# A change to a kernel

A Trainium2 kernel in raw Bass. Each change is traced through the code before it is run; then its result is given, and at the end why.

## The inputs

From the reference program:

~~~python
D_MODEL = 1024
BATCH = 1
SEQ = 512
DEPTH = 1
MEM_LEN = 256
HEAD_DIM = 64
A_HEADS = 8
A_KV_HEADS = 2
A_HALF_WIN = 128
B_HEADS = 8
B_BRANCHES = ((128, 1), (512, 4), (2048, 16))
MIX_WIDTH = (A_HEADS + B_HEADS) * HEAD_DIM
IN_SIZES = (A_HEADS * HEAD_DIM, A_KV_HEADS * HEAD_DIM, A_KV_HEADS * HEAD_DIM,
            B_HEADS * HEAD_DIM, B_HEADS * HEAD_DIM, B_HEADS * HEAD_DIM)
N_BUCKETS = 32
MAX_DISTANCE = 1024
X_HEADS = 4
X_HEAD_DIM = D_MODEL // X_HEADS
N_GROUPS = 4
EXPERTS_PER_GROUP = 8
TOP_K = 2
D_EXPERT = 512
ALPHA = (2.0 * DEPTH) ** 0.25
BETA = (8.0 * DEPTH) ** -0.25
LN_EPS = 1e-5
NEG = -1e30
kernel_name = "hybrid_dilated_window_moe_encoder"
~~~

The reference program's inputs, by name, type and shape:

~~~text
x: float32 [1, 512, 1024]
mem: float32 [1, 256, 1024]
ln_in_g: float32 [1024]
ln_in_b: float32 [1024]
w_in: float32 [1, 1024, 2304]
rel_bias: float32 [32, 16]
sink_a: float32 [1, 8]
norm_a_g: float32 [1, 512]
norm_b_g: float32 [1, 512]
w_out: float32 [1, 1024, 1024]
ln1_g: float32 [1, 1024]
ln1_b: float32 [1, 1024]
xq: float32 [1, 1024, 1024]
xkv: float32 [1, 1024, 2048]
xo: float32 [1, 1024, 1024]
ln2_g: float32 [1, 1024]
ln2_b: float32 [1, 1024]
w_group: float32 [1, 1024, 4]
b_group: float32 [1, 4]
w_router: float32 [1, 1024, 32]
b_router: float32 [1, 32]
w_gate: float32 [1, 4, 8, 1024, 512]
w_up: float32 [1, 4, 8, 1024, 512]
w_down: float32 [1, 4, 8, 512, 1024]
ln3_g: float32 [1, 1024]
ln3_b: float32 [1, 1024]
~~~

## The kernel

This version passes the check below. Parts that the changes do not touch are left out, as marked.

~~~python
from contextlib import ExitStack
import concourse.bass as bass
from concourse import mybir
F32 = mybir.dt.float32
F32R = mybir.dt.float32r
BF16 = mybir.dt.bfloat16
I32 = mybir.dt.int32
U32 = mybir.dt.uint32
ALU = mybir.AluOpType
ACT = mybir.ActivationFunctionType
AX = mybir.AxisListType.X
P = 128
D = 1024
KC = D // P
SEQ = 512
NT = SEQ // P
MEM = 256
MT = MEM // P
HD = 64
XH, XD = 4, 256
NG, EG = 4, 8
NE = NG * EG
FE = 512
FC = FE // P
# ... lines 25 to 28 left out
HALF = 64
UNIT = 4096
LEVELS = SEQ // P
COLS = (LEVELS + 1) * NE
# ... lines 33 to 40 stand in the diff
        ("xo", 1, "DD", None), ("h2T", 4, "AD", None)]
JOBS, EVAC, BANK, _ring = {}, "", [], 0
# ... lines 43 to 48 left out
def job_of(name, i):
    return JOBS[name][i]
def evacs(engine, job):
    return sum(letter in (engine, "B") for letter in EVAC[:job + 1])
SLABS = ["xk0", "xk1", "xv0", "xv1", "qa", "kava", "qb", "kb", "vb", "wo0", "wo1", "xq0", "xq1", "xo0", "xo1"]
LAST = dict(xk0=job_of("xk", 3), xk1=job_of("xk", 7), xv0=job_of("xv", 1), xv1=job_of("xv", 3), qa=job_of("qa", 3),
            kava=job_of("va", 0), qb=job_of("qb", 3), kb=job_of("kb", 3), vb=job_of("vb", 3), wo0=job_of("mix", 3),
# ... lines 56 to 65 left out
        return list(range(NT))
    return [k for k in (tile - 1, tile, tile + 1) if 0 <= k < NT]
# ... lines 68 to 74 stand in the diff
    slab_src = {"xk0": wk(xkv, 0, 512), "xk1": wk(xkv, 512, 1024), "xv0": wk(xkv, 1024, 1536),
                "xv1": wk(xkv, 1536, 2048), "qa": wk(w_in, 0, 512), "kava": wk(w_in, 512, 768),
# ... lines 77 to 82 left out
    with ExitStack() as ctx:
        def sb(name, shape, dt=F32):
            return ctx.enter_context(nc.sbuf_tensor(name, shape, dt))
        def sem(name):
            return ctx.enter_context(nc.semaphore(name))
        PS = ctx.enter_context(nc.psum_tensor("PS", [P, 8, 512], F32))
        arena = -(-nc.sbuf_base // 32) * 32
        units = sb("units", [P, 6 * UNIT])
        R2 = sb("R2", [P, 4096])
        Q = sb("Q", [P, 9216])
# ... lines 93 to 100 left out
        aT_lo = parts("aT_lo", 5 * UNIT, UNIT)[:, :].rearrange("p (k s) -> p k s", k=KC)
# ... lines 102 to 104 left out
        H = sb("H", [P, NT, D])
        aT_hi = parts("aT_hi", 6 * UNIT, 4096)[:, :].rearrange("p (k s) -> p k s", k=KC)
        h2T = R2[:, :].rearrange("p (k s) -> p k s", k=KC)
        Y = R2[:, :].rearrange("p (t f) -> p t f", t=NT)
# ... lines 109 to 114 left out
        va = Q[:, 2560:3072].rearrange("p (t f) -> p t f", t=NT)
# ... lines 116 to 121 left out
        XKV = sb("XKV", [P, 4096])
        xkT = XKV[:, 0:2048].rearrange("p (k s) -> p k s", k=KC)
        xv = XKV[:, 2048:4096].rearrange("p (t f) -> p t f", t=MT)
# ... lines 125 to 127 left out
        XW = sb("XW", [P, 3072])
        toep_a = lambda s: XW[:, s * 3 * P:(s + 1) * 3 * P]
        onehot = XW[0:32, 0:1024]
        maskrow = XW[0:16, 1024:2048]
        biasrow = XW[0:16, 2048:3072]
        xprob = lambda h: (XW[:, 0:1024] if h % 2 == 0 else lnG[:, :]).rearrange("p (t m) -> p t m", t=NT)
        xprobT = XW[:, 1024:3072].rearrange("p (b m s) -> p b m s", b=2, m=MT)
        ident = sb("ident", [P, P])
        relb = sb("relb", [32, 16])
# ... lines 137 to 146 left out
        ssq = sb("ssq", [P, 8])
        rms = sb("rms", [P, 8])
# ... lines 149 to 161 stand in the diff
        posJ = XW[:, 0:NT * COLS].rearrange("p (t c) -> p t c", t=NT)
        rankJ = XW[:, 640:640 + NT * COLS].rearrange("p (t c) -> p t c", t=NT)
# ... lines 164 to 167 left out
        tmp = XW[:, 1584:1712].rearrange("p (t c) -> p t c", t=NT)
        first = XW[:, 1712:1840].rearrange("p (t c) -> p t c", t=NT)
        second = XW[:, 1840:1968].rearrange("p (t c) -> p t c", t=NT)
        small = XW[:, 1968:2016].rearrange("p (n t) -> p n t", t=NT)
        countJ = XW[0:1, 2048:2048 + COLS].bitcast(I32)
# ... lines 173 to 179 left out
        iota_s = sb("iota_s", [P, P], BF16)
        before = sb("before", [P, P], BF16)
# ... lines 182 to 188 stand in the diff
        mem_in = [sem(f"mem_in{t}") for t in range(MT)]
        x_in = [sem(f"x_in{t}") for t in range(NT)]
        lng_in = [sem(f"lng_in{i}") for i in range(4)]
        slab_in = [sem(f"slab_in{i}") for i in range(STAGES)]
# ... lines 193 to 196 left out
        job_done = sem("job_done")
        evac_act = sem("evac_act")
        evac_dve = sem("evac_dve")
# ... lines 200 to 202 left out
        var_ok, rstd_ok, h_ok = map(sem, ["var_ok", "rstd_ok", "h_ok"])
# ... lines 204 to 208 left out
        xpt_act, xpt_dve, xpv_done, xo_act, xo_dve = map(sem, ["xpt_act", "xpt_dve", "xpv_done", "xo_act", "xo_dve"])
        dve_chain, pool_chain, act_chain = map(sem, ["dve_chain", "pool_chain", "act_chain"])
        out_done = sem("out_done")
        router_in = sem("router_in")
# ... lines 213 to 228 stand in the diff
        def waits_evac(eng, job):
            eng.wait_ge(evac_act, evacs("A", job))
# ... lines 231 to 236 stand in the diff
            return ap.rearrange("p (t s) -> p t s", s=P)[:, :, ::-1]
        def tiles(ap):
# ... lines 239 to 253 left out
        def _(sp):
            for t in range(MT):
                sp.dma_start(memR[:, t, :], mem[0, P * t:P * t + P, :]).then_inc(mem_in[t], 16)
            def load_slab(s):
                i = SLABS.index(s)
                if i >= STAGES:
                    sp.wait_ge(job_done, LAST[SLABS[i - STAGES]] + 1)
                if s == "xq0":
                    sp.wait_ge(pv_done, 64)
                if s == "kava":
                    sp.dma_start(slab(s)[:, :, 0:256], slab_src[s]).then_inc(slab_in[i % STAGES], 16)
                elif i == 0:
                    for c in range(PIECES):
                        sp.dma_start(piece(slab(s), s, c), piece(slab_src[s], s, c)).then_inc(first_in[c], 16)
                else:
                    sp.dma_start(slab(s), slab_src[s]).then_inc(slab_in[i % STAGES], 16)
            load_slab("xk0")
            load_slab("xk1")
            for t in range(NT):
                sp.dma_start(H[:, t, :], x[0, P * t:P * t + P, :]).then_inc(x_in[t], 16)
# ... lines 274 to 288 stand in the diff
            sp.wait_ge(job_done, job_of("vb", 3) + 1)
            for q in range(8):
# ... lines 291 to 334 left out
        def _(pool):
            chain = [0]
            def link(ins):
                chain[0] += 1
                ins.then_inc(pool_chain, 1)
                pool.wait_ge(pool_chain, chain[0])
# ... lines 341 to 353 left out
            def layer_rstd(n):
                t = n % NT
                pool.wait_ge(var_ok, n + 1)
                link(nc.gpsimd.tensor_scalar(rstd[:, t:t + 1], meanvar[:, t, 1:2], EPS, None, ALU.add))
                nc.gpsimd.tensor_tensor(rstd[:, t:t + 1], rstd[:, t:t + 1], half_neg[:, 0:1], ALU.pow).then_inc(rstd_ok, 1)
            def split_lo(name):
                i = SLABS.index(name)
                for c in range(PIECES):
                    pool.wait_ge(hi_ok, PIECES * i + c + 1)
                    nc.gpsimd.tensor_tensor(piece(slab_lo(i), name, c), piece(slab(name), name, c),
                                            piece(slab_hi(i), name, c).bitcast(F32), ALU.subtract).then_inc(lo_pool, 1)
# ... lines 365 to 367 left out
            for g in range(2):
                pool.wait_ge(ssq_ok, NT * (g + 1))
# ... lines 370 to 406 stand in the diff
                        pool.wait_ge(yd_ok[s], p * 2 + (u + 1))
                    pool.sem_inc(pool_turn, 1)
                    with pool.If(now > HALF):
                        scatter(u, P)
                    with pool.Else():
                        scatter(u, HALF)
# ... lines 413 to 420 stand in the diff
        @block.scalar
        def _(act):
            act.dma_start(relb[:, :], rel_bias).then_inc(table_in, 16)
            act.dma_start(onehot, bucket_onehot).then_inc(table_in, 16)
# ... lines 425 to 434 left out
            def split_hi(name):
                i = SLABS.index(name)
                if i:
                    act.wait_ge(slab_in[i % STAGES], landings(name))
                if i >= 2:
                    act.wait_ge(job_done, LAST[SLABS[i - 2]] + 1)
                for c in range(PIECES):
                    if i == 0:
                        act.wait_ge(first_in[c], 16)
                    if name in ("wo0", "wo1"):
                        for k in range(2 * c, 2 * c + 2):
                            last = nc.scalar.activation(slab_hi(i)[:, k, :], slab(name)[:, k, :], ACT.Copy,
                                                        scale=gains[:, k:k + 1])
                    else:
                        last = nc.scalar.activation(piece(slab_hi(i), name, c), piece(slab(name), name, c), ACT.Copy)
                    last.then_inc(hi_ok, 1)
            def tile_hi(name, i, dst, backwards=False):
                job = job_of(name, i)
                act.wait_ge(job_done, job + 1)
                nc.scalar.activation(half_tile(dst, i, backwards), PS[:, BANK[job], :].rearrange("p (c s) -> p c s", c=4),
                                     ACT.Copy).then_inc(evac_act, 1)
            for i in range(4):
                tile_hi("memT", i, memT_hi)
            split_hi("xk0")
            for i in my_jobs("xk"):
# ... lines 460 to 470 stand in the diff
                    split_hi("kava")
            split_hi("qb")
            act.wait_ge(job_done, job_of("ka", 0) + 1)
# ... lines 474 to 479 left out
                job_copy(job_of("qb", i), flipped(qbT[:, i, :]), tiles(PS[:, BANK[job_of("qb", i)], :]), -HD ** -0.5)
# ... lines 481 to 537 left out
            def exps(h):
                for u in (2 * h, 2 * h + 1):
# ... lines 540 to 542 left out
                    for i in range(2):
                        nc.scalar.activation(xprob(h)[:, 2 * (u % 2) + i, :], PS[:, u % 4, 256 * i:256 * i + 256], ACT.Exp,
                                             bias=xnmax[:, 2 * u + i:2 * u + i + 1], scale=-1.0,
# ... lines 546 to 564 left out
            load_norm(2, ln2_g, ln2_b)
            act.dma_start(router_w[:, :, 0:NG], w_group[0].rearrange("(k p) n -> p k n", p=P)).then_inc(router_in, 16)
# ... lines 567 to 576 stand in the diff
            act.wait_ge(gexp_in, 2)
# ... lines 578 to 588 stand in the diff
                    def y_left(s):
                        act.wait_ge(down_done[s], p * 2 + (u + 1))
                        nc.scalar.activation(yrow(u)[HALF * s:HALF * s + HALF, 0:512], PS[0:HALF, 5 + s, :],
                                             ACT.Copy).then_inc(ya_ok[s], 1)
                    silu_of(0)
                    with act.If(n > HALF):
# ... lines 595 to 603 stand in the diff
                    with act.If(n > HALF):
                        y_left(1)
                    with act.Else():
                        act.sem_inc(ya_ok[1], 1)
# ... lines 608 to 611 left out
        def _(dve):
            chain = [0]
            def link(ins):
                chain[0] += 1
                ins.then_inc(dve_chain, 1)
                dve.wait_ge(dve_chain, chain[0])
# ... lines 618 to 633 left out
            def norm_apply(n):
                t = n % NT
                dve.wait_ge(var_ok, n + 1)
                dve.wait_ge(lng_in[n // NT], 32)
                link(nc.vector.scalar_tensor_tensor(H[:, t, :], H[:, t, :], meanvar[:, t, 0:1], lnG[:, :],
                                                    ALU.subtract, ALU.mult))
                dve.wait_ge(rstd_ok, n + 1)
                nc.vector.scalar_tensor_tensor(H[:, t, :], H[:, t, :], rstd[:, t:t + 1], lnB[:, :],
                                               ALU.mult, ALU.add).then_inc(h_ok, 1)
            def split_lo(name):
                i = SLABS.index(name)
                for c in range(PIECES):
                    dve.wait_ge(hi_ok, PIECES * i + c + 1)
                    if name in ("wo0", "wo1"):
                        for k in range(2 * c, 2 * c + 2):
                            last = nc.vector.scalar_tensor_tensor(slab_lo(i)[:, k, :], slab(name)[:, k, :], gains[:, k:k + 1],
                                                                  slab_hi(i)[:, k, :].bitcast(F32), ALU.mult, ALU.subtract)
                    else:
                        last = nc.vector.tensor_tensor(piece(slab_lo(i), name, c), piece(slab(name), name, c),
                                                       piece(slab_hi(i), name, c).bitcast(F32), ALU.subtract)
                    last.then_inc(lo_dve, 1)
            def tile_lo(name, i, hi, lo, backwards=False):
                job = job_of(name, i)
                dve.wait_ge(job_done, job + 1)
                dve.wait_ge(evac_act, evacs("A", job))
                nc.vector.tensor_tensor(half_tile(lo, i, backwards), PS[:, BANK[job], :].rearrange("p (c s) -> p c s", c=4),
                                        half_tile(hi, i, backwards).bitcast(F32), ALU.subtract).then_inc(evac_dve, 1)
# ... lines 661 to 672 stand in the diff
                    split_lo("xk1")
                if i == 3:
                    for t in range(NT):
                        norm_stats(t)
                if i == 5:
                    norm_apply(0)
# ... lines 679 to 692 stand in the diff
                    split_lo("kava")
            split_lo("qb")
            job_copy(job_of("va", 0), va.rearrange("p t f -> p (t f)"), PS[:, BANK[job_of("va", 0)], :])
            for i in my_jobs("qb"):
                job_copy(job_of("qb", i), flipped(qbT[:, i, :]), tiles(PS[:, BANK[job_of("qb", i)], :]), -HD ** -0.5)
# ... lines 698 to 707 left out
            for m in range(34):
                if m < 32:
                    for n in (2 * m, 2 * m + 1):
# ... lines 711 to 716 left out
                        if pair < 4:
                            dve.wait_ge(toep_a_in, 16)
                            bias = toep_a(head)[:, x0 - (TZ0 - P):x0 - (TZ0 - P) + w]
# ... lines 720 to 866 left out
            nc.vector.engine_nop().then_inc(chosen_ok, 1)
            tt(small[:, 4, :], small[:, 3, :], small[:, 2, :], ALU.subtract).then_inc(gexp_in, 1)
            link(stt(tmp, second, 2.0, first, ALU.mult, ALU.add))
            link(nc.vector.tensor_copy(rankJ.rearrange("p t (l e) -> p t l e", e=NE),
# ... lines 871 to 885 stand in the diff
            link(reduce(lev[:, 0:1], counts, AX, ALU.max))
            link(ts(lev[:, 1:2], lev[:, 0:1], 1.0 * P, 1.0, ALU.is_gt, ALU.add))
# ... lines 888 to 893 stand in the diff
                ts(idxf[:, 2:3], idx[:, 0:1], 0.0, 1.0 * OOB, ALU.is_equal, ALU.mult)
                ts(idxf[:, 3:4], idx[:, 0:1], 1.0 * SEQ, -1.0 * SEQ, ALU.mult, ALU.add)
                wait_for(ts(idxf[:, 1:2], idx[:, 2:3], 1.0 * P, None, ALU.mult))
# ... lines 897 to 906 stand in the diff
            link(ts(small[:, 7, :], small[:, 4, :], 1.0, None, ALU.add))
            link(nc.vector.reciprocal(small[:, 8, :], small[:, 7, :]))
            link(tt(gatew[:, :, 0], small[:, 8, :], small[:, 6, :], ALU.mult))
# ... lines 910 to 917 stand in the diff
                    seen = [0]
                    def loop_link(ins):
                        seen[0] += 1
# ... lines 921 to 926 stand in the diff
                    dve.wait_ge(idxmm_done, p * 2 + (u + 1))
# ... lines 928 to 932 left out
                    def y_right(s):
                        dve.wait_ge(down_done[s], p * 2 + (u + 1))
                        nc.vector.tensor_copy(yrow(u)[HALF * s:HALF * s + HALF, 512:1024],
                                              PS[HALF:P, 5 + s, :]).then_inc(yd_ok[s], 1)
                    gated(0)
                    with dve.If(n > HALF):
# ... lines 939 to 952 stand in the diff
                        y_right(1)
                    with dve.Else():
                        dve.sem_inc(yd_ok[1], 1)
# ... lines 956 to 967 left out
        def _(pe):
            def free(job):
                before = [j for j in range(job) if BANK[j] == BANK[job]]
                if before and EVAC[before[-1]] == "A":
                    pe.wait_ge(evac_act, evacs("A", before[-1]))
                elif before:
                    pe.wait_ge(evac_dve, evacs("D", before[-1]))
            def transposes(job, src, width=4):
                for c in range(width):
                    last = nc.tensor.transpose(PS[:, BANK[job], P * c:P * c + P], src[:, P * c:P * c + P], ident[:, :])
                last.then_inc(job_done, 1)
# ... lines 979 to 997 left out
            pe.wait_ge(ident_ok, 1)
# ... lines 999 to 1010 stand in the diff
            for c in range(PIECES):
                for i in range(4):
                    last = product(PS[:, BANK[job_of("xk", i)], 0:MEM], weight_columns("xk0", i), act_rows(memT_hi, memT_lo),
                                   "xk0", (2 * c, 2 * c + 2))
                    if c == PIECES - 1:
                        last.then_inc(job_done, 1)
            for i in range(4, 8):
                name = f"xk{i // 4}"
# ... lines 1019 to 1033 stand in the diff
                product(PS[:, BANK[job], :], weight_columns(name, c), act_rows(aT_hi, aT_lo),
                        name if c == 0 else None).then_inc(job_done, 1)
# ... lines 1036 to 1051 left out
            def scores(n):
# ... lines 1053 to 1056 left out
                rows = slice(HD * hb, HD * hb + HD)
# ... lines 1058 to 1215 left out
                    nc.tensor.matmul(PS[:, 5, NE * t:NE * t + NE], before[:, :] if s == t else ones[:, :], chosen[:, s, :],
                                     start=(s == 0), stop=(s == t))
# ... lines 1218 to 1243 stand in the diff
                            nc.tensor.matmul(PS[0:HALF, s, :], xgT(u)[:, k, slots], gate_w(u)[:, k, :],
                                             start=(k == 0), stop=(k == KC - 1))
# ... lines 1246 to 1248 left out
                    def down(s):
                        slots = slice(HALF * s, HALF * s + HALF)
                        for k in range(FC):
                            nc.tensor.matmul(PS[0:HALF, 5 + s, :], hidT(u)[:, k, slots], down_w(u)[:, k, 0:512],
                                             start=(k == 0), stop=(k == FC - 1))
                            last = nc.tensor.matmul(PS[HALF:P, 5 + s, :], hidT(u)[:, k, slots], down_w(u)[:, k, 512:1024],
                                                    start=(k == 0), stop=(k == FC - 1))
# ... lines 1256 to 1278 stand in the diff
                        if u or not first_pair(p):
                            pe.wait_ge(ya_ok[s], p * 2 + u)
                            pe.wait_ge(yd_ok[s], p * 2 + u)
# ... lines 1282 to 1289 left out
def shape_tables():
# ... lines 1291 to 1295 left out
    onehot = (np.arange(32)[:, None] == bucket[None]).astype(np.float32)
# ... lines 1297 to 1316 left out
~~~

## The check

Each version is built for the chip and then run in the instruction-level simulator with its race detector on. The run must end, and the outputs must be finite and agree with the reference within bounds. A version can fail by a data race, a semaphore race, a deadlock, NaN or inf, wrong values, a read of memory that it has not written, or a refusal by the build. The simulator fills memory that was never written with NaN and refuses most reads of bytes that still belong to an earlier tile.

## Change 1, to the kernel above

~~~diff
--- before.py
+++ after.py
@@ -33,8 +33,8 @@
 OOB = 4096
 TZW = 896
 TZ0 = 384
-PLAN = [("memT", 4, "BB", None), ("bias", 2, "DD", None), ("xk", 8, "AD", None), ("xv", 4, "AD", None),
-        ("hT", 8, "BB", None), ("qa", 4, "AD", None), ("ka", 1, "A", None), ("va", 1, "D", None), ("qb", 4, "AD", None),
+PLAN = [("memT", 4, "BB", None), ("xk", 8, "AD", None), ("bias", 2, "DD", None), ("xv", 2, "AD", None),
+        ("hT", 4, "BB", None), ("xv", 1, "A", None), ("hT", 4, "BB", None), ("xv", 1, "D", None), ("qa", 4, "AD", None), ("ka", 1, "A", None), ("va", 1, "D", None), ("qb", 4, "AD", None),
         ("kb", 4, "AD", None), ("vb", 4, "AD", None), ("yT", 4, "BB", (4, 5, 4, 5)), ("yT", 4, "BB", (6, 7, 4, 5)),
         ("mix", 7, "DD", None), ("h1T", 4, "BB", (4, 5, 6, 7)), ("mix", 1, "DD", None), ("h1T", 4, "BB", (4, 5, 6, 7)),
         ("xq", 4, "AD", None), ("xq", 4, "AD", (4, 5, 6, 7)), ("xo", 7, "DD", None), ("h2T", 4, "AD", (5, 6, 7, 5)),
@@ -68,7 +68,6 @@
 def build(nc, x, mem, ln_in_g, ln_in_b, w_in, rel_bias, sink_a, norm_a_g, norm_b_g, w_out, ln1_g, ln1_b,
           xq, xkv, xo, ln2_g, ln2_b, w_group, b_group, w_router, b_router, w_gate, w_up, w_down,
           ln3_g, ln3_b, bucket_onehot, band_mask, out):
-    h2_dram = nc.dram_tensor("h2_dram", (SEQ, D), F32, kind="Internal").ap()
     y_dram = nc.dram_tensor("y_dram", (2 * SEQ, D), F32, kind="Internal").ap()
     bias_dram = nc.dram_tensor("bias_dram", (16, 1024), F32, kind="Internal").ap()
     wk = lambda w, a, b: w[0, :, a:b].rearrange("(k p) n -> p k n", p=P)
@@ -149,13 +148,18 @@
         xnmax = sb("xnmax", [P, 16])
         xrsum = sb("xrsum", [P, 16])
         xrinv = sb("xrinv", [P, 16])
-        xg = lambda u: Q[:, 1024 * u:1024 * u + 1024]
-        xgT = lambda u: Q[:, 2048 + 1024 * u:3072 + 1024 * u].rearrange("p (k s) -> p k s", k=KC)
-        hid = Q[:, 4096:4608]
-        silu = Q[:, 4608:5632].rearrange("p (b f) -> p b f", b=2)
-        hidT = lambda u: Q[:, 5632 + 512 * u:6144 + 512 * u].rearrange("p (k s) -> p k s", k=FC)
-        yrow = lambda u: Q[:, 6656 + 1024 * u:7680 + 1024 * u]
-        pick = lambda u: Q[:, 8704 + 256 * u:8960 + 256 * u].bitcast(BF16).rearrange("p (t s) -> p t s", t=NT)
+        h2_part = lambda i: (XKV[:, 2048 * i:2048 * i + 2048] if i < 2 else Q[:, 7168:9216]).bitcast(BF16).rearrange(
+            "p (t f) -> p t f", t=NT)
+        rest = Q[:, 6144:7168]
+        xg = lambda s: R2[:, 2048 + 512 * s:2560 + 512 * s]
+        silu = R2[:, 3072:4096].rearrange("p (b f) -> p b f", b=2)
+        yrow = lambda u: R2[:, 1024 * u:1024 + 1024 * u]
+        xgT = lambda u: Q[:, 1024 * u:1024 + 1024 * u].rearrange("p (k s) -> p k s", k=KC)
+        hid = Q[:, 2048:2560]
+        hidT = lambda u: Q[:, 2560 + 512 * u:3072 + 512 * u].rearrange("p (k s) -> p k s", k=FC)
+        in_bf16 = lambda start: Q[:, start:start + 256].bitcast(BF16).rearrange("p (t s) -> p t s", t=NT)
+        pick = lambda u: in_bf16(3584 + 256 * u)
+        ranked = lambda u: in_bf16(4096 + 256 * u)
         gate_w = lambda u: unit(3 * u).rearrange("p (k n) -> p k n", k=KC)
         up_w = lambda u: unit(3 * u + 1).rearrange("p (k n) -> p k n", k=KC)
         down_w = lambda u: unit(3 * u + 2).rearrange("p (k n) -> p k n", k=FC)
@@ -182,7 +186,6 @@
         ones = sb("ones", [P, P], BF16)
         numbers = sb("numbers", [P, NT, 3], BF16)
         idxf = sb("idxf", [P, 5])
-        gidx = sb("gidx", [P, 2], U32)
         sidx = sb("sidx", [P, 2], U32)
         sidx_next = sb("sidx_next", [P, 2])
         small_in, gain_in, table_in = map(sem, ["small_in", "gain_in", "table_in"])
@@ -213,16 +216,17 @@
         gate_in = [sem(f"gate_in{u}") for u in range(2)]
         up_in = [sem(f"up_in{u}") for u in range(2)]
         down_in = [sem(f"down_in{u}") for u in range(2)]
-        h2_out = sem("h2_out")
+        part_ok, rest_ok = map(sem, ["part_ok", "rest_ok"])
+        parts_act = sem("parts_act")
         logits_done, gexp_in, gexp_ok, chosen_ok, pos_done, table_ok = map(
             sem, ["logits_done", "gexp_in", "gexp_ok", "chosen_ok", "pos_done", "table_ok"])
         pick_ok, idxmm_done, idx_ok, sidx_ok = map(sem, ["pick_ok", "idxmm_done", "idx_ok", "sidx_ok"])
-        row_in = [sem(f"row_in{u}") for u in range(2)]
         row_out = [sem(f"row_out{u}") for u in range(2)]
-        xt2_done, xgt_act, xgt_dve, ht_done, hidt_ok = map(sem, ["xt2_done", "xgt_act", "xgt_dve", "ht_done", "hidt_ok"])
-        gu_done, silu_ok, hid_ok, down_done, ya_ok, yd_ok = (
+        ht_done, hidt_ok = map(sem, ["ht_done", "hidt_ok"])
+        gu_done, silu_ok, hid_ok, down_done, ya_ok, yd_ok, rows_done, rows_ok, xt2_done, xgt_act, xgt_dve = (
             [sem(f"{name}{s}") for s in range(2)]
-            for name in ("gu_done", "silu_ok", "hid_ok", "down_done", "ya_ok", "yd_ok"))
+            for name in ("gu_done", "silu_ok", "hid_ok", "down_done", "ya_ok", "yd_ok", "rows_done", "rows_ok",
+                         "xt2_done", "xgt_act", "xgt_dve"))
         dve_loop, alpha_ok, comb_used, pool_turn = map(sem, ["dve_loop", "alpha_ok", "comb_used", "pool_turn"])
         comb_in = [sem(f"comb_in{u}") for u in range(2)]
         block = ctx.enter_context(nc.Block())
@@ -231,6 +235,8 @@
             eng.wait_ge(evac_dve, evacs("D", job))
         def first_pair(p):
             return isinstance(p, int) and p == 0
+        def from_halves(s):
+            return PS[:, 2 + s, :].rearrange("p (c b s) -> p c b s", c=4, b=2)
         def col_of(p, u):
             return slice(2 * p + u, 2 * p + u + 1) if isinstance(p, int) else bass.ds(p * 2 + u, 1)
         def flipped(ap):
@@ -274,15 +280,17 @@
             sp.dma_start(lnG[:, :], ln_in_g.rearrange("(a f) -> a f", a=1).partition_broadcast(P)).then_inc(lng_in[0], 16)
             sp.dma_start(lnB[:, :], ln_in_b.rearrange("(a f) -> a f", a=1).partition_broadcast(P)).then_inc(lng_in[0], 16)
             load_slab("xv0")
+            load_slab("xv1")
+            load_slab("qa")
             sp.wait_ge(evac_dve, evacs("D", job_of("bias", 1)))
             sp.dma_start(bias_dram, biasrow).then_inc(bias_out, 16)
             sp.wait_ge(bias_out, 16)
             sp.dma_start(XW[:, :].rearrange("p (h w) -> p h w", h=8),
                          bass.AP(bias_dram.tensor, 1 + TZ0 - P, [[1, P], [1024, 8], [1, 3 * P]])).then_inc(toep_a_in, 16)
             sp.dma_start(nsink[:, :], sink_a.partition_broadcast(P)).then_inc(small_in, 16)
-            for s in SLABS[3:11]:
+            for s in SLABS[5:11]:
                 load_slab(s)
-                if s == "qa":
+                if s == "kava":
                     for g, gain in enumerate((norm_a_g, norm_b_g)):
                         sp.dma_start(gains[:, 4 * g:4 * g + 4], gain[0].rearrange("(k p) -> p k", p=P),
                                      allow_slow_non_contiguous=True).then_inc(gain_in, 16)
@@ -370,37 +378,33 @@
                 part = slice(NT * g, NT * g + NT)
                 link(nc.gpsimd.tensor_scalar(rms[:, part], ssq[:, part], 1.0 / 512, EPS, ALU.mult, ALU.add))
                 nc.gpsimd.tensor_tensor(rms[:, part], rms[:, part], half_neg[:, part], ALU.pow).then_inc(rms_ok, 1)
-            for n in range(NT, 3 * NT):
-                if n == NT:
-                    split_lo("xq0")
-                if n == 2 * NT:
-                    split_lo("xo1")
+            def h2_parts(t):
+                pool.wait_ge(parts_act, 2 * t + 1)
+                nc.gpsimd.tensor_tensor(rest, H[:, t, :], h2_part(0)[:, t, :], ALU.subtract).then_inc(rest_ok, 1)
+                pool.wait_ge(rest_ok, t + 1)
+                pool.wait_ge(parts_act, 2 * t + 2)
+                nc.gpsimd.tensor_tensor(h2_part(2)[:, t, :], rest, h2_part(1)[:, t, :], ALU.subtract).then_inc(part_ok, 1)
+                pool.wait_ge(part_ok, t + 1)
+            split_lo("xq0")
+            for n in range(NT, 2 * NT):
                 layer_rstd(n)
-            def gather(u, rows):
-                pool.indirect_dma_start(xg(u)[0:rows], None, h2_dram, bass.IndirectOffsetOnAxis(gidx[0:rows, u:u + 1], 0),
-                                        bounds_check=SEQ - 1, oob_is_err=False).then_inc(row_in[u], 16)
+            split_lo("xo1")
+            for n in range(2 * NT, 3 * NT):
+                if n == 3 * NT - 1:
+                    h2_parts(0)
+                layer_rstd(n)
+            for t in range(1, NT):
+                h2_parts(t)
             def scatter(u, rows):
                 pool.indirect_dma_start(y_dram, bass.IndirectOffsetOnAxis(sidx[0:rows, u:u + 1], 0), yrow(u)[0:rows], None,
                                         bounds_check=2 * SEQ - 1, oob_is_err=False).then_inc(row_out[u], 16)
             pool.wait_ge(table_ok, 1)
             pairs = pool.value_load(n_pairs, min_val=NE // 2, max_val=NE // 2 * LEVELS)
-            pool.wait_ge(h2_out, 16 * NT)
-            for w in range(2):
-                pool.wait_ge(idx_ok, w + 1)
-                gather(w, P)
             nc.gpsimd.tensor_scalar(H[:, :, :].rearrange("p t f -> p (t f)"), H[:, :, :].rearrange("p t f -> p (t f)"),
                                     ALPHA, None, ALU.mult).then_inc(alpha_ok, 1)
             def visits(p):
                 for u in range(2):
                     now = pool.value_load(countJ[:, col_of(p, u)], min_val=0, max_val=SEQ)
-                    then = pool.value_load(countJ[:, col_of(p, u + 2)], min_val=0, max_val=SEQ)
-                    pool.wait_ge(idx_ok, p * 2 + (u + 3))
-                    pool.wait_ge(xt2_done, p * 2 + (u + 1))
-                    pool.sem_inc(pool_turn, 1)
-                    with pool.If(then > HALF):
-                        gather(u, P)
-                    with pool.Else():
-                        gather(u, HALF)
                     pool.wait_ge(sidx_ok, p * 2 + (u + 1))
                     for s in range(2):
                         pool.wait_ge(ya_ok[s], p * 2 + (u + 1))
@@ -413,8 +417,6 @@
             visits(0)
             with pool.Fori(1, pairs) as p:
                 visits(p)
-            for u in range(2):
-                pool.wait_ge(row_in[u], pairs * 16 + 16)
             pool.sem_inc(pool_turn, 1)
             for n in range(3 * NT, 4 * NT):
                 layer_rstd(n)
@@ -460,11 +462,13 @@
                 job_copy(job_of("xk", i), xkT[:, i, :], PS[:, BANK[job_of("xk", i)], 0:MEM])
                 if i % 4 == 0:
                     split_hi(("xk1", "xv0")[i // 4])
+            split_hi("xv1")
             for i in my_jobs("xv"):
                 job_copy(job_of("xv", i), xv[:, i % 2, 512 * (i // 2):512 * (i // 2) + 512], PS[:, BANK[job_of("xv", i)], :])
-                split_hi(("xv1", "qa")[i // 2])
-            for i in range(8):
-                tile_hi("hT", i, aT_hi)
+                for j in range(2 * i, 2 * i + 4):
+                    tile_hi("hT", j, aT_hi)
+                if i == 0:
+                    split_hi("qa")
             for i in my_jobs("qa"):
                 job_copy(job_of("qa", i), flipped(qaT[:, i, :]), tiles(PS[:, BANK[job_of("qa", i)], :]), -HD ** -0.5)
                 if i == 0:
@@ -567,10 +571,18 @@
             act.dma_start(router_w[:, :, NG:NR], w_router[0].rearrange("(k p) n -> p k n", p=P)).then_inc(router_in, 16)
             act.dma_start(router_b[:, 0:NG], b_group.partition_broadcast(P)).then_inc(router_in, 16)
             act.dma_start(router_b[:, NG:NR], b_router.partition_broadcast(P)).then_inc(router_in, 16)
+            def h2_parts(t):
+                act.wait_ge(h_ok, 2 * NT + t + 1)
+                nc.scalar.activation(h2_part(0)[:, t, :], H[:, t, :], ACT.Copy).then_inc(parts_act, 1)
+                act.wait_ge(rest_ok, t + 1)
+                nc.scalar.activation(h2_part(1)[:, t, :], rest, ACT.Copy).then_inc(parts_act, 1)
             for i in my_jobs("h2T"):
+                if i == 4:
+                    h2_parts(0)
                 job_copy(job_of("h2T", i), half_tile(h2T, i),
                          PS[:, BANK[job_of("h2T", i)], :].rearrange("p (c s) -> p c s", c=4))
-                act.dma_start(h2_dram[P * (i // 2):P * (i // 2) + P, :], H[:, i // 2, :]).then_inc(h2_out, 16)
+            for t in range(1, NT):
+                h2_parts(t)
             load_norm(3, ln3_g, ln3_b)
             act.wait_ge(gexp_in, 1)
             nc.scalar.activation(gexp, gexp, ACT.Exp).then_inc(gexp_ok, 1)
@@ -578,11 +590,27 @@
             nc.scalar.activation(small[:, 4, :], small[:, 4, :], ACT.Exp).then_inc(gexp_ok, 1)
             act.wait_ge(table_ok, 1)
             pairs = act.value_load(n_pairs, min_val=NE // 2, max_val=NE // 2 * LEVELS)
-            act.wait_ge(xt2_done, 1)
-            nc.scalar.activation(xgT(0)[:, 0:4, :], PS[:, 2, :].rearrange("p (c s) -> p c s", c=4), ACT.Copy).then_inc(xgt_act, 1)
+            def rows_of(s, count):
+                act.wait_ge(rows_done[s], count)
+                nc.scalar.activation(xg(s), PS[:, 2 + s, :], ACT.Copy).then_inc(rows_ok[s], 1)
+            def xgt_left(u, s, count):
+                act.wait_ge(xt2_done[s], count)
+                nc.scalar.activation(xgT(u)[:, 0:4, HALF * s:HALF * s + HALF], from_halves(s)[:, :, 0], ACT.Copy).then_inc(xgt_act[s], 1)
+            first_n = act.value_load(countJ[:, 0:1], min_val=0, max_val=SEQ)
+            rows_of(0, 1)
+            with act.If(first_n > HALF):
+                rows_of(1, 1)
+            with act.Else():
+                act.sem_inc(rows_ok[1], 1)
+            xgt_left(0, 0, 1)
+            with act.If(first_n > HALF):
+                xgt_left(0, 1, 1)
+            with act.Else():
+                act.sem_inc(xgt_act[1], 1)
             def visits(p):
                 for u in range(2):
                     n = act.value_load(countJ[:, col_of(p, u)], min_val=0, max_val=SEQ)
+                    then = act.value_load(countJ[:, col_of(p, u + 1)], min_val=0, max_val=SEQ)
                     def silu_of(s):
                         act.wait_ge(gu_done[s], p * 2 + (u + 1))
                         nc.scalar.activation(silu[HALF:P, s, :], PS[0:HALF, s, :], ACT.Silu).then_inc(silu_ok[s], 1)
@@ -595,9 +623,16 @@
                         silu_of(1)
                     with act.Else():
                         act.sem_inc(silu_ok[1], 1)
-                    act.wait_ge(xt2_done, p * 2 + (u + 2))
-                    nc.scalar.activation(xgT(1 - u)[:, 0:4, :], PS[:, 2, :].rearrange("p (c s) -> p c s", c=4),
-                                         ACT.Copy).then_inc(xgt_act, 1)
+                    rows_of(0, p * 2 + (u + 2))
+                    with act.If(then > HALF):
+                        rows_of(1, p * 2 + (u + 2))
+                    with act.Else():
+                        act.sem_inc(rows_ok[1], 1)
+                    xgt_left(1 - u, 0, p * 2 + (u + 2))
+                    with act.If(then > HALF):
+                        xgt_left(1 - u, 1, p * 2 + (u + 2))
+                    with act.Else():
+                        act.sem_inc(xgt_act[1], 1)
                     if not first_pair(p):
                         act.wait_ge(row_out[u], p * 16)
                     y_left(0)
@@ -661,12 +696,6 @@
             for i in range(4):
                 tile_lo("memT", i, memT_hi, memT_lo)
             split_lo("xk0")
-            dve.wait_ge(table_in, 48)
-            for i in range(2):
-                job = job_of("bias", i)
-                dve.wait_ge(job_done, job + 1)
-                nc.vector.scalar_tensor_tensor(biasrow[:, 512 * i:512 * i + 512], PS[0:16, BANK[job], :], -1.0,
-                                               maskrow[:, 512 * i:512 * i + 512], ALU.mult, ALU.add).then_inc(evac_dve, 1)
             for i in my_jobs("xk"):
                 job_copy(job_of("xk", i), xkT[:, i, :], PS[:, BANK[job_of("xk", i)], 0:MEM])
                 if i == 1:
@@ -679,14 +708,25 @@
                     split_lo("xv0")
                 if i == 7:
                     norm_apply(1)
+            dve.wait_ge(table_in, 48)
+            for i in range(2):
+                job = job_of("bias", i)
+                dve.wait_ge(job_done, job + 1)
+                nc.vector.scalar_tensor_tensor(biasrow[:, 512 * i:512 * i + 512], PS[0:16, BANK[job], :], -1.0,
+                                               maskrow[:, 512 * i:512 * i + 512], ALU.mult, ALU.add).then_inc(evac_dve, 1)
+            norm_apply(2)
+            norm_apply(3)
             for i in my_jobs("xv"):
+                if i == 3:
+                    for j in range(4, 8):
+                        tile_lo("hT", j, aT_hi, aT_lo)
                 job_copy(job_of("xv", i), xv[:, i % 2, 512 * (i // 2):512 * (i // 2) + 512], PS[:, BANK[job_of("xv", i)], :])
-                norm_apply(2 + i // 2)
-            split_lo("qa")
+                if i == 1:
+                    for j in range(4):
+                        tile_lo("hT", j, aT_hi, aT_lo)
+                    split_lo("qa")
             dve.wait_ge(small_in, 16)
             link(nc.vector.tensor_scalar(nsink[:, :], nsink[:, :], -1.0, None, ALU.mult))
-            for i in range(8):
-                tile_lo("hT", i, aT_hi, aT_lo)
             for i in my_jobs("qa"):
                 job_copy(job_of("qa", i), flipped(qaT[:, i, :]), tiles(PS[:, BANK[job_of("qa", i)], :]), -HD ** -0.5)
                 if i == 1:
@@ -871,15 +911,13 @@
                                        tmp.unsqueeze(2).to_broadcast([P, NT, LEVELS + 1, NE])))
             dve.wait_ge(pos_done, 1)
             link(stt(tmp, PS[:, 5, 0:P].rearrange("p (t c) -> p t c", t=NT), 1.0, chosen, ALU.add, ALU.mult))
-            for level in range(LEVELS + 1):
-                last = ts(posJ[:, :, NE * level:NE * level + NE], tmp, -1.0 - P * level, None, ALU.add)
-            link(last)
+            link(ts(posJ[:, :, 0:NE], tmp, -1.0, None, ALU.add))
             def pick_rows(u, col):
                 for t in range(NT):
-                    last = ts(pick(u)[:, t, :], iota_s[:, :], posJ[:, t, col], rankJ[:, t, col], ALU.is_equal, ALU.mult)
+                    ts(pick(u)[:, t, :], iota_s[:, :], posJ[:, t, col], None, ALU.is_equal)
+                    last = ts(ranked(u)[:, t, :], iota_s[:, :], posJ[:, t, col], rankJ[:, t, col], ALU.is_equal, ALU.mult)
                 last.then_inc(pick_ok, 1)
             pick_rows(0, slice(0, 1))
-            pick_rows(1, slice(1, 2))
             counts = PS[0:1, 5, P:P + NE]
             for level in range(LEVELS + 1):
                 ts(countJ[:, NE * level:NE * level + NE], counts, -1.0 * P * level, 0.0, ALU.add, ALU.max)
@@ -888,6 +926,10 @@
             for level in range(2, LEVELS):
                 link(stt(lev[:, 1:2], lev[:, 0:1], 1.0 * P * level, lev[:, 1:2], ALU.is_gt, ALU.add))
             ts(n_pairs, lev[:, 1:2], NE / 2, None, ALU.mult).then_inc(table_ok, 1)
+            for level in range(1, LEVELS + 1):
+                last = ts(posJ[:, :, NE * level:NE * level + NE], tmp, -1.0 - P * level, None, ALU.add)
+            link(last)
+            pick_rows(1, slice(1, 2))
             def tokens_of_slots(u, wait_for):
                 idx = PS[:, 7, 0:3]
                 ts(idxf[:, 0:1], idx[:, 0:1], -0.5, 1.5, ALU.mult, ALU.add)
@@ -897,10 +939,9 @@
                 wait_for(tt(idxf[:, 1:2], idxf[:, 1:2], idx[:, 1:2], ALU.add))
                 wait_for(stt(idxf[:, 4:5], idxf[:, 1:2], idxf[:, 0:1], idxf[:, 2:3], ALU.mult, ALU.add))
                 wait_for(tt(sidx_next[:, u:u + 1], idxf[:, 4:5], idxf[:, 3:4], ALU.add))
-                nc.vector.tensor_copy(gidx[:, u:u + 1], idxf[:, 4:5]).then_inc(idx_ok, 1)
-            for w in range(2):
-                dve.wait_ge(idxmm_done, w + 1)
-                tokens_of_slots(w, link)
+                nc.vector.engine_nop().then_inc(idx_ok, 1)
+            dve.wait_ge(idxmm_done, 1)
+            tokens_of_slots(0, link)
             dve.wait_ge(gexp_ok, 2)
             link(reduce(small[:, 5, :], gexp, AX, ALU.add))
             link(nc.vector.reciprocal(small[:, 6, :], small[:, 5, :]))
@@ -910,8 +951,15 @@
             link(tt(gatew[:, :, 1], gatew[:, :, 0], small[:, 4, :], ALU.mult))
             dve.wait_ge(table_ok, 1)
             pairs = dve.value_load(n_pairs, min_val=NE // 2, max_val=NE // 2 * LEVELS)
-            dve.wait_ge(xt2_done, 1)
-            nc.vector.tensor_copy(xgT(0)[:, 4:8, :], PS[:, 3, :].rearrange("p (c s) -> p c s", c=4)).then_inc(xgt_dve, 1)
+            def xgt_right(u, s, count):
+                dve.wait_ge(xt2_done[s], count)
+                nc.vector.tensor_copy(xgT(u)[:, 4:8, HALF * s:HALF * s + HALF], from_halves(s)[:, :, 1]).then_inc(xgt_dve[s], 1)
+            first_n = dve.value_load(countJ[:, 0:1], min_val=0, max_val=SEQ)
+            xgt_right(0, 0, 1)
+            with dve.If(first_n > HALF):
+                xgt_right(0, 1, 1)
+            with dve.Else():
+                dve.sem_inc(xgt_dve[1], 1)
             per_visit = 4
             def visits(p):
                 for u in range(2):
@@ -921,6 +969,7 @@
                         ins.then_inc(dve_loop, 1)
                         dve.wait_ge(dve_loop, p * (2 * per_visit) + (per_visit * u + seen[0]))
                     n = dve.value_load(countJ[:, col_of(p, u)], min_val=0, max_val=SEQ)
+                    then = dve.value_load(countJ[:, col_of(p, u + 1)], min_val=0, max_val=SEQ)
                     if not first_pair(p):
                         dve.wait_ge(row_out[u], p * 16)
                     nc.vector.tensor_copy(sidx[:, u:u + 1], sidx_next[:, u:u + 1]).then_inc(sidx_ok, 1)
@@ -939,14 +988,15 @@
                         gated(1)
                     with dve.Else():
                         dve.sem_inc(hid_ok[1], 1)
-                    dve.wait_ge(xt2_done, p * 2 + (u + 2))
-                    nc.vector.tensor_copy(xgT(1 - u)[:, 4:8, :],
-                                          PS[:, 3, :].rearrange("p (c s) -> p c s", c=4)).then_inc(xgt_dve, 1)
                     dve.wait_ge(ht_done, p * 2 + (u + 1))
                     nc.vector.tensor_copy(hidT(u), PS[:, 4, :].rearrange("p (c s) -> p c s", c=FC)).then_inc(hidt_ok, 1)
-                    dve.wait_ge(idxmm_done, p * 2 + (u + 3))
-                    dve.wait_ge(row_in[u], p * 16 + 16)
-                    tokens_of_slots(u, loop_link)
+                    xgt_right(1 - u, 0, p * 2 + (u + 2))
+                    with dve.If(then > HALF):
+                        xgt_right(1 - u, 1, p * 2 + (u + 2))
+                    with dve.Else():
+                        dve.sem_inc(xgt_dve[1], 1)
+                    dve.wait_ge(idxmm_done, p * 2 + (u + 2))
+                    tokens_of_slots(1 - u, loop_link)
                     assert seen[0] == per_visit
                     y_right(0)
                     with dve.If(n > HALF):
@@ -999,12 +1049,6 @@
             for i in range(4):
                 pe.wait_ge(mem_in[i // 2], 16)
                 transposes(job_of("memT", i), memR[:, i // 2, 512 * (i % 2):512 * (i % 2) + 512])
-            pe.wait_ge(table_in, 48)
-            for i in range(2):
-                job = job_of("bias", i)
-                free(job)
-                nc.tensor.matmul(PS[0:16, BANK[job], :], relb[:, :], onehot[:, 512 * i:512 * i + 512], start=True,
-                                 stop=True).then_inc(job_done, 1)
             waits_evac(pe, job_of("memT", 3))
             for i in range(4):
                 free(job_of("xk", i))
@@ -1019,15 +1063,22 @@
                 free(job_of("xk", i))
                 product(PS[:, BANK[job_of("xk", i)], 0:MEM], weight_columns(name, i % 4), act_rows(memT_hi, memT_lo),
                         name if i % 4 == 0 else None).then_inc(job_done, 1)
+            pe.wait_ge(table_in, 48)
+            for i in range(2):
+                job = job_of("bias", i)
+                free(job)
+                nc.tensor.matmul(PS[0:16, BANK[job], :], relb[:, :], onehot[:, 512 * i:512 * i + 512], start=True,
+                                 stop=True).then_inc(job_done, 1)
             for i in range(4):
                 name = f"xv{i // 2}"
                 free(job_of("xv", i))
                 product(PS[:, BANK[job_of("xv", i)], :], act_columns(memT_hi, memT_lo, i % 2), weight_rows(name),
                         name if i % 2 == 0 else None).then_inc(job_done, 1)
-            for i in range(8):
-                pe.wait_ge(h_ok, i // 2 + 1)
-                free(job_of("hT", i))
-                transposes(job_of("hT", i), H[:, i // 2, 512 * (i % 2):512 * (i % 2) + 512])
+                if i in (1, 2):
+                    for j in range(4 * i - 4, 4 * i):
+                        pe.wait_ge(h_ok, j // 2 + 1)
+                        free(job_of("hT", j))
+                        transposes(job_of("hT", j), H[:, j // 2, 512 * (j % 2):512 * (j % 2) + 512])
             waits_evac(pe, job_of("hT", 7))
             def from_columns(job, name, c):
                 free(job)
@@ -1218,26 +1269,45 @@
             for t in range(NT):
                 last = nc.tensor.matmul(PS[:, 5, P:P + NE], ones[:, :], chosen[:, t, :], start=(t == 0), stop=(t == NT - 1))
             last.then_inc(pos_done, 1)
+            def gather(u, s):
+                slots = slice(HALF * s, HALF * s + HALF)
+                for t in range(NT):
+                    for i in range(3):
+                        first, end = (t == 0 and i == 0), (t == NT - 1 and i == 2)
+                        nc.tensor.matmul(PS[0:HALF, 2 + s, :], pick(u)[:, t, slots], h2_part(i)[:, t, 0:512], start=first, stop=end)
+                        last = nc.tensor.matmul(PS[HALF:P, 2 + s, :], pick(u)[:, t, slots], h2_part(i)[:, t, 512:1024],
+                                                start=first, stop=end)
+                last.then_inc(rows_done[s], 1)
             def slot_tokens(u):
                 for t in range(NT):
-                    last = nc.tensor.matmul(PS[:, 7, 0:3], pick(u)[:, t, :], numbers[:, t, :], start=(t == 0), stop=(t == NT - 1))
+                    last = nc.tensor.matmul(PS[:, 7, 0:3], ranked(u)[:, t, :], numbers[:, t, :], start=(t == 0), stop=(t == NT - 1))
                 last.then_inc(idxmm_done, 1)
-            def turn_rows(u):
-                for c in range(KC):
-                    last = nc.tensor.transpose(PS[:, 2 + c // 4, P * (c % 4):P * (c % 4) + P], xg(u)[:, P * c:P * c + P], ident[:, :])
-                last.then_inc(xt2_done, 1)
+            def turn_rows(s, count):
+                pe.wait_ge(rows_ok[s], count)
+                for c in range(4):
+                    last = nc.tensor.transpose(PS[:, 2 + s, P * c:P * c + P], xg(s)[:, P * c:P * c + P], ident[:, :])
+                last.then_inc(xt2_done[s], 1)
             pe.wait_ge(pick_ok, 1)
+            pe.wait_ge(part_ok, NT)
+            gather(0, 0)
             slot_tokens(0)
-            pe.wait_ge(pick_ok, 2)
-            pe.wait_ge(idx_ok, 1)
-            slot_tokens(1)
-            pe.wait_ge(row_in[0], 16)
-            turn_rows(0)
+            pe.wait_ge(table_ok, 1)
+            first_n = pe.value_load(countJ[:, 0:1], min_val=0, max_val=SEQ)
+            with pe.If(first_n > HALF):
+                gather(0, 1)
+            with pe.Else():
+                pe.sem_inc(rows_done[1], 1)
+            turn_rows(0, 1)
+            with pe.If(first_n > HALF):
+                turn_rows(1, 1)
+            with pe.Else():
+                pe.sem_inc(xt2_done[1], 1)
             pe.wait_ge(table_ok, 1)
             pairs = pe.value_load(n_pairs, min_val=NE // 2, max_val=NE // 2 * LEVELS)
             def visits(p):
                 for u in range(2):
                     n = pe.value_load(countJ[:, col_of(p, u)], min_val=0, max_val=SEQ)
+                    then = pe.value_load(countJ[:, col_of(p, u + 1)], min_val=0, max_val=SEQ)
                     def gate_up(s):
                         slots = slice(HALF * s, HALF * s + HALF)
                         for k in range(KC):
@@ -1256,23 +1326,32 @@
                         last.then_inc(down_done[s], 1)
                     pe.wait_ge(gate_in[u], p * 16 + 16)
                     pe.wait_ge(up_in[u], p * 16 + 16)
-                    pe.wait_ge(xgt_act, p * 2 + (u + 1))
-                    pe.wait_ge(xgt_dve, p * 2 + (u + 1))
+                    for s in range(2):
+                        pe.wait_ge(xgt_act[s], p * 2 + (u + 1))
+                        pe.wait_ge(xgt_dve[s], p * 2 + (u + 1))
                     gate_up(0)
                     with pe.If(n > HALF):
                         gate_up(1)
                     with pe.Else():
                         pe.sem_inc(gu_done[1], 1)
-                    pe.wait_ge(row_in[1 - u], p * 16 + (16 if u == 0 else 32))
-                    turn_rows(1 - u)
-                    pe.wait_ge(pick_ok, p * 2 + (u + 3))
-                    pe.wait_ge(idx_ok, p * 2 + (u + 2))
-                    slot_tokens(u)
+                    pe.wait_ge(pick_ok, p * 2 + (u + 2))
+                    gather(1 - u, 0)
+                    with pe.If(then > HALF):
+                        gather(1 - u, 1)
+                    with pe.Else():
+                        pe.sem_inc(rows_done[1], 1)
+                    pe.wait_ge(idx_ok, p * 2 + (u + 1))
+                    slot_tokens(1 - u)
                     pe.wait_ge(hid_ok[0], p * 2 + (u + 1))
                     pe.wait_ge(hid_ok[1], p * 2 + (u + 1))
                     for c in range(FC):
                         last = nc.tensor.transpose(PS[:, 4, P * c:P * c + P], hid[:, P * c:P * c + P], ident[:, :])
                     last.then_inc(ht_done, 1)
+                    turn_rows(0, p * 2 + (u + 2))
+                    with pe.If(then > HALF):
+                        turn_rows(1, p * 2 + (u + 2))
+                    with pe.Else():
+                        pe.sem_inc(xt2_done[1], 1)
                     pe.wait_ge(down_in[u], p * 16 + 16)
                     pe.wait_ge(hidt_ok, p * 2 + (u + 1))
                     for s in range(2):
~~~

### Trace

1. Hunks in order.
   - PLAN: bias moves after xk; xv and hT interleave.
   - `h2_dram` goes. Q and R2 are relaid: `h2_part` in XKV and Q[7168:9216], `rest`, `xg`, `silu`, `yrow`, `xgT`, `hid`, `hidT`, `pick`, `ranked`.
   - `gidx` goes. Semaphores: `h2_out` and `row_in` go; `part_ok`, `rest_ok`, `parts_act`, `rows_done`, `rows_ok` come; `xt2_done`, `xgt_act`, `xgt_dve` become pairs.
   - `from_halves` views bank 2+s.
   - SP loads xv1 and qa before the bias DMAs.
   - Pool: `h2_parts` comes; the row gather goes.
   - ACT: xv/hT order, `h2_parts`, `rows_of`, `xgt_left`.
   - DVE: bias moves, `pick_rows` writes two masks, `xgt_right`, tokens one visit ahead.
   - PE: matmul gather into banks 2 and 3, `turn_rows` per half.

2. Job order. PLAN gives xv0, xv1, hT0-3, xv2, hT4-7, xv3. PE: `if i in (1, 2)` makes range(0,4) after xv1 and range(4,8) after xv2. ACT visits xv 0 and 2, each followed by hT 0-3 and 4-7. DVE: xv1, hT0-3, then hT4-7, xv3. All three match, so the counts of `evacs` hold. PE bias jobs stand after xk7, and DVE evacuates them after its xk loop. Closed.

3. Slab order. Is `hi_ok` still counted in slab order? ACT now does xk1, xv0, xv1, qa (after xv0 and hT0-3), then kava. qa is slab 4 and waits on `LAST["xv0"]`, job xv1, which PE issues before hT. kava waits on xv3, which precedes the qa jobs. No cycle. The places of `memT_hi` and `memT_lo`, which xv2 and xv3 read after hT0 has been evacuated, are in left-out lines; nothing printed puts them under `aT_hi` or `aT_lo`.

4. `h2_parts`. Pool at t: waits `parts_act` 2t+1, writes `rest`, `rest_ok` t+1; ACT reads `rest` and makes `parts_act` 2t+2; Pool waits for that and writes part 2. For t=1 Pool waits 3 before rewriting `rest`, which lies after ACT's read counted as 2. At t=3 the values are 7 and 8. Could ACT at `i == 4` stall the chain? It needs `rest_ok` 1, which Pool reaches after `layer_rstd(10)`, whose tile needs no h2T4 evacuation; DVE's placing is left out. XKV was last read before the xo jobs. Whether an xo operand lies in Q[6144:7680] is left out.

5. In-place `ALPHA` scaling of H on Pool. The `h2_out` wait is gone. ACT's reads of H are covered by `parts_act` 8, and PE's transposes by `table_ok`, which follows the logits. That closes it.

6. Layout in Q: xgT 0:2048, hid 2048:2560, hidT 2560:3584, pick 3584:4096, ranked 4096:4608, rest 6144:7168, part 2 at 7168:9216. R2: yrow 0:2048, xg 2048:3072, silu 3072:4096. Disjoint. xg overwrites h2T after `rows_done`, which PE raises after its logits matmuls. PE completes matmuls in order.

7. Gather values. Each half accumulates 4 x 3 = 12 matmuls, with start at t=0, i=0. Partitions 0:64 and 64:128 of one bank are different quadrants, so the Trainium skill (PSUM) leaves the two groups' written-bits independent. The three bf16 parts restore the row. Empty slots give zero. `turn_rows` chunk c has slots of feature block c in columns 0:64 and of block 4+c in 64:128; `from_halves` reads them as b=0 and b=1. Correct.

8. Pick counts, visit v = 2p+u. PE waits `pick_ok` v+2: 2 at v=0 from the prologue, 3 at v=1 from DVE's visit 0. `idx_ok` v+1 is 1 at v=0 and 2 at v=1. DVE waits `idxmm_done` v+2 and makes four chained steps, matching `per_visit`. In the prologue `slot_tokens(0)` stands before `gather(0, 1)`: can DVE's next rows overwrite pick(0)? Before the visits DVE runs `xgt_right(0, 1, 1)` when first_n exceeds 64, which waits `xt2_done[1]`, behind that gather. Closed. For the last visit col v+1 is at most 128, below COLS = 160.

9. Half counts. When then <= 64, PE, ACT and DVE all take their Else and each raises its own semaphore once, so every pair grows by one a visit. `gather(1 - u, s)` overwrites bank 2+s only after `xgt_act[s]` and `xgt_dve[s]` reached v+1. `rows_ok` orders ACT's read of the bank before the transposes. PE against each reader is ordered.

10. The two readers against each other. Formerly ACT read `PS[:, 2, :]` and DVE read `PS[:, 3, :]`. Now ACT does `act.wait_ge(xt2_done[s], count)` and reads `from_halves(s)[:, :, 0]`; DVE does `dve.wait_ge(xt2_done[s], count)` and reads `from_halves(s)[:, :, 1]`. For s=0 both read bank 2 on all 128 partitions. The columns are disjoint, but bank and quadrants are equal. Does any wait part them? ACT before its read: `rows_done`, then `xt2_done`. DVE before its read: in the prologue `gexp_ok`, `idxmm_done`, `table_ok`; in a visit `ht_done`, then `xt2_done`. `xgt_act` and `xgt_dve` are awaited only by PE. Neither engine waits for the other's copy; PE's `turn_rows` releases both with one increment.

11. Is read against read harmless? The Trainium skill's PSUM page says a ScalarE read with a VectorE read of one bank and quadrant raises the collision, disjoint columns included, and mostly returns wrong data. The printed neighbours keep apart: `y_left` reads partitions 0:64 and `y_right` 64:128 of bank 5+s, and `tile_lo` waits `evac_act`. The new pair has neither separation. It recurs at v=0 and every later visit; in a visit DVE comes from the hidT copy and ACT from `rows_of`, so both are typically parked on the same semaphore.

12. Weighing. Order, counts, layout and values close on the printed lines; two aliasing questions rest on left-out lines. The fault met first is the unordered ACT and DVE reading of bank 2, and then bank 3, after `xt2_done`. The forecast is a PSUM bank conflict; the remaining doubt is whether the detector counts two reads as one.

Verdict before the run: it fails with a data race (chance of passing: 30 in 100).

### Result

The version failed with a data race.

~~~text
PsumBankConflict: PSUM bank conflict (core 0): DVE READ(PS) and the earlier Activation READ(PS) both use PSUM bank 2, partitions 0-31, and nothing orders them: the earlier instruction is Activation instruction #284 and engine DVE is only synchronized with Activation instructions through #282.
Prior Instruction I-1090 : ACT Activation wait:S[xt2_done0]>=1 out=[dt.float32@Q_set:[[9216, 128], [128, 4], [1, 64]]] in=[dt.float32@PS_set+1024:[[4096, 128], [128, 4], [1, 64]], 0, 1, 0] func=ActivationFunctionType.Copy  update:S[xgt_act0]++1
Current Instruction I-2393 : DVE TensorCopy wait:S[xt2_done0]>=1 out=[dt.float32@Q_set+512:[[9216, 128], [128, 4], [1, 64]]] in=[dt.float32@PS_set+1088:[[4096, 128], [128, 4], [1, 64]]]  update:S[xgt_dve0]++1
~~~

## Trying a fix

Step 10 found it: Activation #284 is `xgt_left(0, 0, 1)` and the DVE TensorCopy is `xgt_right(0, 0, 1)`, both reading bank 2 after `xt2_done0` reaches 1. DVE knows Activation only through #282, so `xgt_right` must also wait for `xgt_act[s]`; that covers bank 3 too.

~~~diff
--- before.py
+++ after.py
@@ -954,4 +954,5 @@
             def xgt_right(u, s, count):
                 dve.wait_ge(xt2_done[s], count)
+                dve.wait_ge(xgt_act[s], count)
                 nc.vector.tensor_copy(xgT(u)[:, 4:8, HALF * s:HALF * s + HALF], from_halves(s)[:, :, 1]).then_inc(xgt_dve[s], 1)
             first_n = dve.value_load(countJ[:, 0:1], min_val=0, max_val=SEQ)
~~~

`xgt_act[s]` rises once a visit, so the same `count` names the matching ACT copy in the prologue and in both halves of every visit. ACT reaches that copy without needing DVE's, and its next increment follows the counted ones, so neither a deadlock nor a semaphore race should come of it. PE already waits for both before `gather`. The remaining risk is a fault later in the visits or in the left-out tail. Chance of passing: 77 in 100.

The patched version passed the check.

The pass confirms that `dve.wait_ge(xgt_act[s], count)` orders DVE's copy after ACT's without a deadlock in the simulator; the patched version was not run on a chip. The patch cures the fault. It gives up the overlap of the two copies of one half; ACT's copy of half 1 may still run beside DVE's of half 0. Letting ACT wait for `xgt_dve[s]` instead would also part the pair, but was not run.

## Why change 1 failed

The deciding rule is that two engines may not access one PSUM bank and quadrant at once, reads included and disjoint columns no excuse; it is in the message and in the Trainium skill's PSUM page. Before the change a bank of its own for each reader kept them apart, and giving each half of the slots one bank removed that. On a chip the two copies can raise the collision error and read wrong data when they overlap in time.

The trace in hindsight. The forecast was right. Steps 10 and 11 decided it, and both hold: the first finds the unordered pair, the second supplies the read-against-read rule. The result settles step 12's doubt whether the detector counts two reads. Steps 3 and 4 left aliasing and DVE's placing to left-out lines; the patched version keeps that layout and order, so its pass speaks for them in the simulator only and does not prove them. Step 8's closing of pick(0) rests on DVE's wait for `xt2_done[1]`, which the patched version keeps.

To carry over. When a change re-slices a PSUM result by rows instead of by bank, list which engines access each bank and quadrant after it. Accesses by two engines that nothing orders need different banks or quadrants, or a wait between them, even if both are reads and their columns are disjoint.
